# A change to a kernel

A Trainium2 kernel in raw Bass. Each change is traced through the code before it is run; then its result is given, and at the end why.

## The inputs

From the reference program:

~~~python
D_MODEL = 1024
BATCH = 1
SEQ = 1024
DEPTH = 1
DEC_BATCH = 8
DEC_SEQ = 8
PAST_LEN = 2048
PAGE_SIZE = 128
ATTN_HEADS = 8
HEAD_DIM = 64
ATTN_WIDTH = ATTN_HEADS * HEAD_DIM
N_KV_HEADS = 2
KV_GROUP = ATTN_HEADS // N_KV_HEADS
IDX_HEADS = 8
IDX_DIM = 64
INDEX_TOPK = 256
ROPE_THETA = 500000.0
Q_BLOCK = 128
CONV_CH = D_MODEL - ATTN_WIDTH
CONV_WIDTH = 31
D_FF = 4 * D_MODEL
RMS_EPS = 1e-6
LN_EPS = 1e-5
IN_SIZES = (ATTN_WIDTH, N_KV_HEADS * HEAD_DIM, N_KV_HEADS * HEAD_DIM,
            IDX_HEADS * IDX_DIM, IDX_DIM, IDX_HEADS, CONV_CH, CONV_CH)
D_IN = sum(IN_SIZES)
kernel_name = 'hymba_conformer_dsa_decoder_step'
_drawn_inputs = setup_inputs
def setup_inputs(seed: int = 0) -> dict:
    key = jax.random.key(seed)
    ks = jax.random.split(key, 24)
    n_pages = PAST_LEN // PAGE_SIZE
    n_used = DEC_BATCH * n_pages
    n_pool = n_used + n_used // 4
    nrm = jax.random.normal
    f32 = jnp.float32
    page_table = jax.random.permutation(ks[0], n_pool)[:n_used].reshape(DEC_BATCH, n_pages).astype(jnp.int32)
    return {
        'x_prompt': nrm(ks[1], (BATCH, SEQ, D_MODEL), f32),
        'x_sample': nrm(ks[2], (DEC_BATCH, DEC_SEQ, D_MODEL), f32),
        'cache_k': nrm(ks[3], (DEPTH, n_pool, PAGE_SIZE, N_KV_HEADS, HEAD_DIM), f32),
        'cache_v': nrm(ks[4], (DEPTH, n_pool, PAGE_SIZE, N_KV_HEADS, HEAD_DIM), f32),
        'cache_idx_k': nrm(ks[5], (DEPTH, n_pool, PAGE_SIZE, IDX_DIM), f32),
        'state_conv': 0.5 * nrm(ks[6], (DEPTH, DEC_BATCH, CONV_WIDTH - 1, CONV_CH), f32),
        'page_table': page_table,
        'norm_mix_pre': 1.0 + 0.05 * nrm(ks[7], (DEPTH, D_MODEL), f32),
        'w_in': nrm(ks[8], (DEPTH, D_MODEL, D_IN), f32) * D_MODEL ** -0.5,
        'conv_dw_w': nrm(ks[9], (DEPTH, CONV_WIDTH, CONV_CH), f32) * CONV_WIDTH ** -0.5,
        'conv_dw_b': 0.02 * nrm(ks[10], (DEPTH, CONV_CH), f32),
        'conv_ln_g': 1.0 + 0.05 * nrm(ks[11], (DEPTH, CONV_CH), f32),
        'conv_ln_b': 0.02 * nrm(ks[12], (DEPTH, CONV_CH), f32),
        'w_out': nrm(ks[13], (DEPTH, ATTN_WIDTH + CONV_CH, D_MODEL), f32) * (ATTN_WIDTH + CONV_CH) ** -0.5,
        'norm_mix_post': 1.0 + 0.05 * nrm(ks[14], (DEPTH, D_MODEL), f32),
        'norm_mlp_pre': 1.0 + 0.05 * nrm(ks[15], (DEPTH, D_MODEL), f32),
        'w_up': nrm(ks[16], (DEPTH, D_MODEL, D_FF), f32) * D_MODEL ** -0.5,
        'w_down': nrm(ks[17], (DEPTH, D_FF, D_MODEL), f32) * D_FF ** -0.5,
        'norm_mlp_post': 1.0 + 0.05 * nrm(ks[18], (DEPTH, D_MODEL), f32),
    }
def setup_inputs(seed=0):
    import zlib
    import numpy as np
    out = dict(_drawn_inputs(seed))
    spreads = {}
    factors = {'conv_ln_b': 3.777}
    for name, (base, spread) in spreads.items():
        noise = np.random.default_rng([zlib.crc32(name.encode()), seed]).standard_normal(out[name].shape)
        drawn = base * np.exp(spread * noise) if base else spread * noise
        out[name] = __import__('jax').numpy.asarray(drawn.astype(out[name].dtype))
    for name, factor in factors.items():
        out[name] = (out[name] * factor).astype(out[name].dtype)
    return out
~~~

## The kernel

This version passes the check below. Parts that the changes do not touch are left out, as marked.

~~~python
from contextlib import ExitStack
import numpy as np
import concourse.bass as bass
from concourse import mybir
F32 = mybir.dt.float32
BF16 = mybir.dt.bfloat16
U32 = mybir.dt.uint32
I32 = mybir.dt.int32
ALU = mybir.AluOpType
ACT = mybir.ActivationFunctionType
AX_X = mybir.AxisListType.X
P = 128
D = 1024
KC = D // P
SEQ = 1024
NB = 8
NT = 8
T = SEQ + NB * NT
RT = SEQ // P + 1
PAST = 2048
PAGE = 128
NPG = PAST // PAGE
RUN = PAST // P
KEYS = PAST + NT
HD = 64
NH = 8
NKV = 2
GRP = NH // NKV
TOPK = 256
CCH = 512
CC = CCH // P
CW = 31
# ... lines 33 to 40 left out
SCALE = HD ** -0.5
# ... lines 42 to 51 left out
SEL_BLOCKS = [i for i in range(SEQ // P) if P * (i + 1) > TOPK]
# ... lines 53 to 57 left out
SC_COLS = _o
MK_OFF = [P * (i * (i + 1) // 2) for i in range(SEQ // P)]
MK_COLS = P * (SEQ // P) * (SEQ // P + 1) // 2
# ... lines 61 to 67 stand in the diff
        ps = whole.enter_context(nc.psum_tensor("ps", [P, 8, 512], F32))
        bank = [ps[:, i, :] for i in range(8)]
        def sb_in(stack, name, shape, dt=F32):
            return stack.enter_context(nc.sbuf_tensor(name, shape, dt))
        def sem(name):
            return whole.enter_context(nc.semaphore(name))
        m = {}
        m["identf"] = sb_in(whole, "identf", [P, P])
        m["identb"] = sb_in(whole, "identb", [P, P], BF16)
        m["moT"] = sb_in(whole, "moT", [P, KC, T])
        m["gvec"] = sb_in(whole, "gvec", [P, 2 * KC + CC * 3])
# ... lines 79 to 82 left out
        with ExitStack() as qkv:
# ... lines 84 to 99 left out
            with ExitStack() as st:
# ... lines 101 to 103 left out
                with ExitStack() as s2:
                    phase_project(nc, s2, sem, sb_in, ps, bank, m, a, out)
                with ExitStack() as s2:
                    phase_select(nc, s2, sem, sb_in, ps, bank, m, a, out)
            with ExitStack() as st:
                phase_attend(nc, st, sem, sb_in, ps, bank, m, a, out)
        with ExitStack() as st:
            phase_out_mlp(nc, st, sem, sb_in, ps, bank, m, a, out)
def phase_project(nc, st, sem, sb_in, ps, bank, m, a, out):
    identf, hT, wring, gvec, neghalf = m["identf"], m["hT"], m["wring"], m["gvec"], m["neghalf"]
# ... lines 114 to 154 left out
    s_te = sem("p_te")
# ... lines 156 to 170 left out
    s_s = sem("p_s")
# ... lines 172 to 202 left out
    with nc.Block() as block:
        @block.sync
        def _(sp):
# ... lines 206 to 231 left out
        def _(pool):
# ... lines 233 to 296 left out
        def _(act):
            def sum_squares(i):
# ... lines 299 to 302 left out
                nc.scalar.activation(square[0:n, :], x[0:n, i % XB, :], ACT.Square,
                                     accum_out=ssq[0:n, i:i + 1]).then_inc(s_sq, 1)
            def normalise(i):
                n = rows_of(i)
                act.wait_ge(s_rs, i + 1)
                nc.scalar.activation(x[0:n, i % XB, :], x[0:n, i % XB, :], ACT.Copy,
                                     scale=rstd[0:n, i:i + 1]).then_inc(s_xn, 1)
# ... lines 310 to 351 left out
        def _(pe):
# ... lines 353 to 438 left out
        def _(dve):
# ... lines 440 to 449 left out
            def take_t(u):
# ... lines 451 to 455 left out
                if g == 0 and i == RT - 1:
                    dve.wait_ge(s_zero, 1)
                    for h2 in range(2):
                        for b2 in range(2):
                            rows = src[h2 * HD:(h2 + 1) * HD, :, :].rearrange("p c (r b t) -> p r c b t", b=2, t=NT)
# ... lines 461 to 471 left out
                elif g == 1:
                    nc.vector.tensor_copy(kiH[0:HD, cols], src[0:HD, 0, :])
                    nc.vector.tensor_copy(kiH[HD:P, cols], src[0:HD, 0, :])
                    if i == RT - 1:
                        rows = src[0:HD, 0, :].rearrange("p (r b t) -> p r b t", b=2, t=NT)
                        for b2 in range(2):
                            nc.vector.tensor_copy(kiN[b2 * HD:(b2 + 1) * HD, :, :], rows[:, :, b2, :])
                    last = nc.vector.tensor_copy(m["kT"][:, cols], src[:, 1, :])
# ... lines 480 to 501 left out
            for k, (i, h) in enumerate(steps):
# ... lines 503 to 506 left out
                if h == 0:
                    nc.vector.tensor_scalar(o, relus[:, k % 2, 0:n], w, None, ALU.mult).then_inc(s_acc, 1)
                else:
                    dve.wait_ge(s_acc, k)
                    nc.vector.scalar_tensor_tensor(out=o, in0=relus[:, k % 2, 0:n], scalar=w, in1=o,
                                                   op0=ALU.mult, op1=ALU.add).then_inc(s_acc, 1)
# ... lines 513 to 524 left out
def convolution(nc, m, s_cv):
    conv, u, dw, gvec = m["moT"][:, CC:KC, :], m["u"], m["dw"], m["gvec"]
    taps = [0]
    def convolve(dve, n):
        for k in range(taps[0], min(taps[0] + n, DVE_CC * CW)):
            c, j = divmod(k, CW)
            o, src = conv[:, c, 0:SEQ], u[:, c, j:j + SEQ]
            if j == 0:
                nc.vector.tensor_scalar(o, src, dw[:, c, 0:1], gvec[:, 2 * KC + c:2 * KC + c + 1],
                                        ALU.mult, ALU.add).then_inc(s_cv, 1)
            else:
                dve.wait_ge(s_cv, k)
                nc.vector.scalar_tensor_tensor(out=o, in0=src, scalar=dw[:, c, j:j + 1], in1=o,
                                               op0=ALU.mult, op1=ALU.add).then_inc(s_cv, 1)
            taps[0] = k + 1
    return convolve
def phase_select(nc, st, sem, sb_in, ps, bank, m, a, out):
    identf, hT, wring, gvec = m["identf"], m["hT"], m["wring"], m["gvec"]
    moT, mask, maskS, scoresS = m["moT"], m["mask"], m["maskS"], m["scoresS"]
    u, us = m["u"], m["us"]
    scores = moT[:, 0:CC, :].rearrange("p c t -> p (c t)")
    conv = moT[:, CC:KC, :]
    wq = sb_in(st, "wq", [P, KC, GRP_COLS[2]])
    SROWS = NB * NT
    QC = GRP_COLS[2]
# ... lines 550 to 555 stand in the diff
    cs = sb_in(st, "csq", [P, 2, RT, HALF])
    bits = sb_in(st, "bits", [P, 32], U32)
# ... lines 558 to 576 left out
    s_c = sem("s_c")
    s_w = [sem(f"s_w{i}") for i in range(3)]
    s_h = sem("s_h")
# ... lines 580 to 585 stand in the diff
    s_cand = sem("s_cand")
    s_keep = sem("s_keep")
    s_v = sem("s_v")
    s_next = sem("s_next")
    s_t = sem("s_t")
    s_tadd = sem("s_tadd")
    s_tr = sem("s_tr")
    s_te = sem("s_te")
# ... lines 594 to 602 left out
    s_un = sem("s_un")
# ... lines 604 to 622 left out
    HEV = 2
    with nc.Block() as block:
        @block.sync
        def _(sp):
# ... lines 627 to 638 left out
            sp.wait_ge(s_te, HEV + 1)
            sp.dma_start(out["conv_p"], tail[0:HIST, 0, :]).then_inc(s_ho, 16)
            sp.wait_ge(s_te, HEV + 2)
# ... lines 642 to 645 left out
        def _(pool):
# ... lines 647 to 649 left out
            pool.wait_ge(s_c, 16 * CONSTS)
# ... lines 651 to 663 left out
            last.then_inc(s_un, 1)
            for i in range(RT):
# ... lines 666 to 668 left out
                cos = cs[0:n, 0, i, :].unsqueeze(1).broadcast_to([n, NH, HALF])
                sin = cs[0:n, 1, i, :].unsqueeze(1).broadcast_to([n, NH, HALF])
# ... lines 671 to 674 left out
                nc.gpsimd.tensor_tensor(t[0], x1, cos, ALU.mult).then_inc(s_ro, 1)
                nc.gpsimd.tensor_tensor(t[1], x2, sin, ALU.mult).then_inc(s_ro, 1)
                nc.gpsimd.tensor_tensor(t[2], x2, cos, ALU.mult).then_inc(s_ro, 1)
                nc.gpsimd.tensor_tensor(t[3], x1, sin, ALU.mult).then_inc(s_ro, 1)
                pool.wait_ge(s_ro, 5 * i + 4)
# ... lines 680 to 685 stand in the diff
                act.wait_ge(s_tr, e + 1)
                hb = NB // HEV
                nc.scalar.copy(us[:, :, e * hb:(e + 1) * hb, 0:HIST],
                               bank[e].rearrange("p (c r) -> p c r", c=CC)[:, :, 0:hb * HIST].rearrange(
                                   "p c (b r) -> p c b r", b=hb)).then_inc(s_te, 1)
            def take_turn(i):
                n = rows_of(i)
                act.wait_ge(s_tq, i + 1)
                nc.scalar.activation(m["qT"][:, :, i * P:i * P + n],
                                     bank[i % 2].rearrange("p (c t) -> p c t", c=4)[:, :, 0:n], ACT.Copy,
                                     scale=SCALE).then_inc(s_tqe, 1)
            def take_q(i):
# ... lines 698 to 701 left out
                nc.scalar.copy(z[0:n, i % 3, :], bank[2 + i % 6][0:n, 0:QC]).then_inc(s_ze, 1)
            def take_u(q):
# ... lines 704 to 706 left out
                b0 = 2 + 2 * (q % 3)
# ... lines 708 to 715 left out
            for it in range(BITS):
                act.wait_ge(s_cand, it + 1)
                for j in ACT_SETS:
                    n, sc, mk = sets[j]
                    last = nc.scalar.activation(mk, sc, ACT.Sign, bias=cand[0:n, j:j + 1].bitcast(F32),
                                                accum_out=count[0:n, j:j + 1])
# ... lines 722 to 748 left out
        def _(pe):
# ... lines 750 to 809 left out
        def _(dve):
# ... lines 811 to 823 left out
            def count_all(which, against, op):
                for j in which:
                    n, sc, mk = sets[j]
                    last = nc.vector.tensor_scalar(mk, sc, against[0:n, j:j + 1].bitcast(F32), None, op, ALU.add,
                                                   accum_out=count[0:n, j:j + 1])
# ... lines 829 to 883 left out
            nc.vector.tensor_scalar(need[:], count[:], -1.0, float(TOPK), ALU.mult, ALU.add).then_inc(s_t, 1)
            dve.wait_ge(s_t, 1)
            dve.wait_ge(s_u, len(uunits))
            for q, j in enumerate(TIE_ORDER):
# ... lines 888 to 893 left out
                last.then_inc(s_t, 1)
                dve.wait_ge(s_t, 3 * q + 2)
                nc.vector.tensor_tensor_scan(order[0:n, 0:w], tie[q % 2][0:n, 0:w], tie[q % 2][0:n, 0:w], 0.0, ALU.add,
                                             ALU.max).then_inc(s_t, 1)
                dve.wait_ge(s_t, 3 * q + 3)
                nc.vector.scalar_tensor_tensor(out=tie[q % 2][0:n, 0:w], in0=order[0:n, 0:w], scalar=need[0:n, j:j + 1],
                                               in1=tie[q % 2][0:n, 0:w], op0=ALU.is_le, op1=ALU.mult).then_inc(s_t, 1)
                dve.wait_ge(s_t, 3 * q + 4)
                for s, dst, _ in tie_parts(j):
# ... lines 903 to 936 stand in the diff
    s_c = sem("a_c")
    s_vn = sem("a_vn")
# ... lines 939 to 941 left out
    s_vp = [sem(f"a_vp{i}") for i in range(2)]
    s_s = sem("a_s")
    s_m = sem("a_m")
    s_p = sem("a_p")
    s_t = sem("a_t")
# ... lines 947 to 955 stand in the diff
    s_sm = sem("a_sm")
    s_sp = sem("a_sp")
# ... lines 958 to 961 left out
    s_sa = sem("a_sa")
    s_sx = sem("a_sx")
# ... lines 964 to 970 stand in the diff
    s_var = sem("a_var")
    s_ve = sem("a_ve")
    s_rs = sem("a_rs")
    s_dg = sem("a_dg")
    s_bc = sem("a_bc")
    s_nm = sem("a_nm")
# ... lines 977 to 984 stand in the diff
    with nc.Block() as block:
        @block.sync
        def _(sp):
            sp.dma_start(ones[:], a["ones"]).then_inc(s_c, 16)
            for b in range(NB):
                sp.dma_start(vnew[:, b, :], v[b * NT:(b + 1) * NT, RT - 1, :]).then_inc(s_vn, 16)
        @block.gpsimd
        def _(pool):
            def load(cache, dst, b, s):
                pool.indirect_dma_start(out=dst, out_offset=None,
# ... lines 995 to 1005 stand in the diff
                r = rows_of(tiles[-1])
                if r < P:
                    nc.gpsimd.tensor_tensor(lnv[0:r, 1, tiles[-1]:tiles[-1] + 1], lnv[0:r, 0, tiles[-1]:tiles[-1] + 1],
                                            neghalf[0:r, :], ALU.pow)
                    tiles = tiles[:-1]
                cols = slice(tiles[0], tiles[-1] + 1)
                nc.gpsimd.tensor_tensor(lnv[:, 1, cols], lnv[:, 0, cols], neghalf[:].broadcast_to([P, len(tiles)]),
                                        ALU.pow).then_inc(s_rs, 1)
            def load_keys(pr):
# ... lines 1015 to 1044 stand in the diff
                    inverse_sigma(k - 1)
        @block.scalar
        def _(act):
# ... lines 1048 to 1085 stand in the diff
                if b >= 2 and q == 0:
                    act.wait_ge(s_ss, b // 2)
                nc.scalar.copy(kpT[:, b % 2, q * 512:(q + 1) * 512], bank[5 + e % 2]).then_inc(s_ke, 1)
            def squares(n):
# ... lines 1090 to 1093 left out
                nc.scalar.activation(sq[:, :, 0:w], conv[:, :, t0:t0 + w], ACT.Square).then_inc(s_sq, 1)
            def swish(n):
                t0, w = TCH[n]
                act.wait_ge(s_nm, n + 1)
                for c in range(CC):
# ... lines 1099 to 1101 left out
                    y = conv[:, c, t0:t0 + w]
                    g, b = gvec[:, 2 * KC + CC + c:2 * KC + CC + c + 1], gvec[:, 2 * KC + 2 * CC + c:2 * KC + 2 * CC + c + 1]
                    nc.scalar.activation(gate[:, q % CC, 0:w], y, ACT.Sigmoid, scale=g, bias=b)
                    nc.scalar.activation(y, y, ACT.Identity, scale=g, bias=b).then_inc(s_y, 1)
            def exponentials(k):
                act.wait_ge(s_sm, k + 1)
                if k >= 1:
# ... lines 1109 to 1114 stand in the diff
            for e in range(PT + 2):
                take_pages(e)
            exponentials(0)
# ... lines 1118 to 1127 left out
                if k >= 1:
                    swish(k - 1)
        @block.tensor
# ... lines 1131 to 1147 stand in the diff
                    for b in range(nb):
# ... lines 1149 to 1181 stand in the diff
                    pe.wait_ge(s_kp[b % 2], 16 * (b // 2 + 1))
                    if e >= 2:
                        pe.wait_ge(s_ke, e - 1)
                    if e % PT < 2 and pr >= 2:
                        pe.wait_ge(s_se, SP_TURNS * (pr - 1))
                    for j in range(4):
                        last = nc.tensor.transpose(bank[5 + e % 2][:, j * P:(j + 1) * P],
                                                   kpage[:, b % 2, (4 * q + j) * P:(4 * q + j + 1) * P],
                                                   identf[:])
# ... lines 1191 to 1205 left out
            def turn_probabilities(pr):
                pe.wait_ge(s_sp, pr + 1)
                pe.wait_ge(s_ke, PT * min(pr + 2, NPAIR))
                for q in range(SP_TURNS):
# ... lines 1210 to 1212 left out
                    for j in range(4 * q, min(4 * q + 4, NPG + 1)):
                        w = P if j < NPG else NT
                        last = nc.tensor.transpose(bank[5 + e % 2][0:w, (j % 4) * P:(j % 4 + 1) * P],
                                                   probS[:, j * P:j * P + w], identf[:])
                    last.then_inc(s_st, 1)
            def pair_values(pr):
                pe.wait_ge(s_se, SP_TURNS * (pr + 1))
                pe.wait_ge(s_vp[pr % 2], 16 * 2 * (pr // 2 + 1))
                if pr >= 1:
                    pe.wait_ge(s_cen, pr)
# ... lines 1223 to 1238 stand in the diff
                for c in range(CC):
                    last = nc.tensor.matmul(ln_wide[:, 0:w], ones[:], conv[:, c, t0:t0 + w],
                                            start=(c == 0), stop=(c == CC - 1))
                last.then_inc(s_sum, 1)
            def row_squares(n):
                pe.wait_ge(s_sq, n + 1)
                pe.wait_ge(s_sn, n + 2)
                for q, i in enumerate(ln_tiles[n]):
# ... lines 1247 to 1251 left out
            def spread_sigma(n):
                pe.wait_ge(s_dg, n + 1)
                for q, i in enumerate(ln_tiles[n]):
                    r = rows_of(i)
                    last = nc.tensor.matmul(ln_wide[:, q * P:q * P + r], ones[0:r, :], spread[0:r, q, 0:r],
# ... lines 1257 to 1263 stand in the diff
            for half in range(2):
                turn_pages(0, half)
            pair_scores(0)
            for half in range(2):
                turn_pages(1, half)
            for k in range(NPAIR):
# ... lines 1270 to 1280 left out
                nc.tensor.transpose(bank[7][:, P:2 * P], aoS[:, k % 2, :], identf[:]).then_inc(s_sa, 1)
# ... lines 1282 to 1284 left out
                    pe.wait_ge(s_sf, 2 * (k + 1))
                    spread_sigma(k - 1)
# ... lines 1287 to 1311 stand in the diff
                    if j >= 4:
                        dve.wait_ge(s_p, j - 3)
# ... lines 1314 to 1327 stand in the diff
                nc.vector.tensor_copy(bq[rows, :, kv, :, :].rearrange("p b g t -> p g b t"),
                                      qT[rows, :, SEQ:T].rearrange("p g (b t) -> p g b t", t=NT)).then_inc(s_bq, 1)
            def normalise(n):
                t0, w = TCH[n]
                dve.wait_ge(s_bc, n + 1)
                nc.vector.tensor_tensor(conv[:, :, t0:t0 + w], conv[:, :, t0:t0 + w],
                                        ln_wide[:, 0:w].unsqueeze(1).broadcast_to([P, CC, w]),
                                        ALU.mult).then_inc(s_nm, 1)
# ... lines 1336 to 1361 left out
            def swish_product(n):
                t0, w = TCH[n]
                for c in range(CC):
# ... lines 1365 to 1367 left out
                    nc.vector.tensor_tensor(y, y, gate[:, q % CC, 0:w], ALU.mult).then_inc(s_done, 1)
            def maximum(k):
                dve.wait_ge(s_ss, k + 1)
                nc.vector.tensor_reduce(sm[:, 0, k:k + 1], ps[:, 0:5, :].rearrange("p b n -> p (b n)")[:, 0:KEYS],
                                        AX_X, ALU.max, negate=True).then_inc(s_sm, 1)
            maximum(0)
            convolve(dve, DVE_CC * CW)
            for k in range(NPAIR):
                for q in range(SP_TURNS):
                    e = SP_TURNS * k + q
                    dve.wait_ge(s_st, e + 1)
# ... lines 1379 to 1385 stand in the diff
                                          bank[5 + e % 2].rearrange("p (b t) -> p b t", t=P)[0:w, 0:nj, :]
                                          ).then_inc(s_se, 1)
# ... lines 1388 to 1397 left out
                nc.vector.tensor_scalar(aoS[:, k % 2, :], bank[7][:, 0:P], sm[:, 2, k:k + 1], None,
                                        ALU.mult).then_inc(s_sn, 1)
                dve.wait_ge(s_sa, k + 1)
                for kv in range(NKV):
                    rows = slice(kv * HD, (kv + 1) * HD)
# ... lines 1403 to 1405 left out
                    nc.vector.tensor_copy(dst, src[:, :, kv, :, :]).then_inc(s_sf, 1)
# ... lines 1407 to 1411 left out
def phase_out_mlp(nc, st, sem, sb_in, ps, bank, m, a, out):
    identf, moT, gvec, neghalf = m["identf"], m["moT"], m["gvec"], m["neghalf"]
# ... lines 1414 to 1445 left out
    s_o = sem("o_o")
# ... lines 1447 to 1456 left out
    s_t = sem("o_t")
# ... lines 1458 to 1494 left out
    with nc.Block() as block:
        @block.sync
        def _(sp):
            def load(n, par, src, w):
                if not (isinstance(n, int) and n < 2):
                    sp.wait_ge(s_wlo, n - 1)
                sp.dma_start(wraw[:, par, :].rearrange("p (k n) -> p k n", n=w), src).then_inc(s_raw[par], 16)
# ... lines 1502 to 1527 left out
        def _(pool):
            def low(n, par, slot_of):
# ... lines 1530 to 1563 left out
        def _(act):
# ... lines 1565 to 1583 left out
            for s in range(RT + 2):
                if s < RT:
# ... lines 1586 to 1589 left out
                    nc.scalar.activation(y[0:r, s % 2, :], both(s)[0:r, :], ACT.Square,
                                         accum_out=stat[0:r, 0, 0, s:s + 1]).then_inc(s_q, 1)
                if 1 <= s <= RT:
# ... lines 1593 to 1596 left out
                    nc.scalar.activation(hrow[0:r, i % 2, :], x2[0:r, i, :], ACT.Square,
                                         accum_out=stat[0:r, 1, 0, i:i + 1]).then_inc(s_q2, 1)
                    act.wait_ge(s_r2, i + 1)
                    nc.scalar.activation(hrow[0:r, i % 2, :], x2[0:r, i, :], ACT.Copy,
                                         scale=stat[0:r, 1, 2, i:i + 1]).then_inc(s_hr, 1)
# ... lines 1602 to 1628 left out
            for i in range(RT):
# ... lines 1630 to 1633 left out
                nc.scalar.activation(hrow3[0:r, i % 2, :], both(i)[0:r, :], ACT.Square,
                                     accum_out=stat[0:r, 2, 0, i:i + 1]).then_inc(s_fq, 1)
        @block.tensor
        def _(pe):
            def product(o, wparts, xparts, first, last):
# ... lines 1639 to 1792 left out
    for pr in range(NB // 2):
# ... lines 1794 to 1865 left out
~~~

## The check

Each version is built for the chip and then run in the instruction-level simulator with its race detector on. The run must end, and the outputs must be finite and agree with the reference within bounds. A version can fail by a data race, a semaphore race, a deadlock, NaN or inf, wrong values, a read of memory that it has not written, or a refusal by the build. The simulator fills memory that was never written with NaN and refuses most reads of bytes that still belong to an earlier tile.

## Change 1, to the kernel above

~~~diff
--- before.py
+++ after.py
@@ -61,7 +61,7 @@
 ACT_SETS = (2, 5, 6)
 SIDE_PACE = 2.0
 DVE_CC = CC - 1
-CONV_PROMPT = (0, 0, 1, 1, 1, 2, 2, 2)
+CONV_PROMPT = (0, 0, 0, 0, 1, 1, 1, 2)
 NSET = len(SEL_BLOCKS) + 1
 def build(nc, a, out):
     with ExitStack() as whole:
@@ -550,6 +550,7 @@
     gate = sb_in(st, "gate", [P, 2, 384])
     unew = sb_in(st, "unew", [P, CC, SROWS])
     hist = sb_in(st, "hist", [NB * HIST // 2, 2, CCH])
+    tapS = sb_in(st, "tapS", [P, CC, NB, NT])
     tail = hist
     z = sb_in(st, "zq", [P, 3, QC])
     rt = sb_in(st, "rtq", [P, 2, 4, NH * HALF])
@@ -580,6 +581,7 @@
     s_ho = sem("s_ho")
     s_dw = sem("s_dw")
     s_cv = m["s_cv"] = sem("s_cv")
+    s_cs = sem("s_cs")
     s_init = sem("s_init")
     s_cnt = sem("s_cnt")
     s_acnt = sem("s_acnt")
@@ -680,6 +682,19 @@
                 nc.gpsimd.tensor_tensor(x1, t[0], t[1], ALU.subtract).then_inc(s_ro, 1)
                 pool.wait_ge(s_ro, 5 * i + 5)
                 nc.gpsimd.tensor_tensor(x2, t[2], t[3], ALU.add).then_inc(s_rot, 1)
+            pool.wait_ge(s_dw, 16)
+            pool.wait_ge(s_te, HEV)
+            pool.wait_ge(s_un, 1)
+            o = conv[:, :, SEQ:T].rearrange("p c (b t) -> p c b t", t=NT)
+            spread4 = lambda x: x.unsqueeze(2).unsqueeze(3).broadcast_to([P, CC, NB, NT])
+            for j in range(CW):
+                if j >= 1:
+                    pool.wait_ge(s_cs, 2 * j)
+                nc.gpsimd.tensor_tensor(tapS[:], us[:, :, :, j:j + NT], spread4(m["dw"][:, :, j]),
+                                        ALU.mult).then_inc(s_cs, 1)
+                pool.wait_ge(s_cs, 2 * j + 1)
+                nc.gpsimd.tensor_tensor(o, tapS[:], spread4(gvec[:, 2 * KC:2 * KC + CC]) if j == 0 else o,
+                                        ALU.add).then_inc(s_cs, 1)
         @block.scalar
         def _(act):
             def take_history(e):
@@ -903,34 +918,43 @@
                     last = nc.vector.tensor_tensor(dst, dst, shaped(j, tie[q % 2], s), ALU.add)
                 last.then_inc(s_tadd, 1)
 def phase_attend(nc, st, sem, sb_in, ps, bank, m, a, out):
-    gvec, neghalf, u, us, dw, s_cv = m["gvec"], m["neghalf"], m["u"], m["us"], m["dw"], m["s_cv"]
+    gvec, neghalf, u, dw, s_cv = m["gvec"], m["neghalf"], m["u"], m["dw"], m["s_cv"]
     conv = m["moT"][:, CC:KC, :]
     identf, identb, moT, mask, maskS = m["identf"], m["identb"], m["moT"], m["mask"], m["maskS"]
     qT, kT, v, repb = m["qT"], m["kT"], m["v"], m["repb"]
     NPAIR = NB // 2
     NBLK = SEQ // P
+    F32R = mybir.dt.float32r
     mx = sb_in(st, "mx", [P, 4])
     rsum = sb_in(st, "rsum", [P, 2, NH])
     rinv = sb_in(st, "rinv", [P, 2, NH])
-    ao = sb_in(st, "ao", [P, 2, GRP, NKV, HD])
     page_row = m["page_row"]
     kpage = sb_in(st, "kpage", [P, 2, RUN * P])
-    vpage = sb_in(st, "vpage", [P, 2, 2, RUN * P])
+    vpage0 = sb_in(st, "vpage0", [P, 2, RUN * P])
     kpT = sb_in(st, "kpT", [P, 2, PAST])
     vnew = sb_in(st, "vnew", [NT, NB, P])
     bq = sb_in(st, "bq", [P, NB, NKV, GRP, NT])
     probS = sb_in(st, "probS", [P, KEYS])
-    probST = sb_in(st, "probST", [P, NPG + 1, P])
+    late = sb_in(st, "late", [P, 2 * NKV * SEQ])
     sm = sb_in(st, "sm", [P, 3, NPAIR])
     aoS = sb_in(st, "aoS", [P, 2, P])
     ones = sb_in(st, "ones", [P, P])
-    tapS = sb_in(st, "tapS", [P, 2, CC, NB, NT])
     lnv = sb_in(st, "lnv", [P, 2, RT])
-    spread = sb_in(st, "spread", [P, 3, P])
-    gate = sb_in(st, "gate_ln", [P, CC, 384])
+    rwide = sb_in(st, "rwide", [P, GRP * P])
+    with ExitStack() as prompt:
+        qS = sb_in(prompt, "qS", [P, 2, NKV, GRP, P], F32R)
+        kH = sb_in(prompt, "kH", [P, NKV, SEQ], F32R)
+        kL = sb_in(prompt, "kL", [P, NKV, SEQ], F32R)
+    with ExitStack() as sample:
+        vpage1 = sb_in(sample, "vpage1", [P, 2, RUN * P])
+    vpage = [vpage0, vpage1]
     prob = kpT[:].rearrange("p s n -> p (s n)")[:, 0:3 * SEQ].rearrange("p (s n) -> p s n", s=3)
-    probT = probST[:].rearrange("p j t -> p (j t)")[:, 0:2 * SEQ].rearrange("p (s b t) -> p s b t", s=2, b=NBLK)
-    product = probS[:, 0:2 * SEQ].rearrange("p (s t) -> p s t", s=2)
+    probT = late[:].rearrange("p (s k b t) -> p s k b t", s=2, k=NKV, b=NBLK)
+    NST = (NPG + 1) * P
+    probST = late[:, 0:NST].rearrange("p (j t) -> p j t", t=P)
+    gate = late[:, NST:NST + CC * 384].rearrange("p (c t) -> p c t", c=CC)
+    spread = late[:, NST + CC * 384:NST + CC * 384 + 3 * P].rearrange("p (q t) -> p q t", t=P)
+    product = probS[:, 0:SEQ]
     sq = u[:, :, 0:384]
     ln_wide = bank[7][:, 0:384]
     ln_var = bank[7][:, 384:384 + RT]
@@ -947,9 +971,12 @@
     s_e = sem("a_e")
     s_o = sem("a_o")
     s_ri = sem("a_ri")
-    s_ao = sem("a_ao")
-    s_at = sem("a_at")
     s_am = sem("a_am")
+    s_kh = sem("a_kh")
+    s_kz = sem("a_kz")
+    s_kl = sem("a_kl")
+    s_qh = sem("a_qh")
+    s_ql = sem("a_ql")
     s_kt = sem("a_kt")
     s_ke = sem("a_ke")
     s_ss = sem("a_ss")
@@ -964,7 +991,6 @@
     s_sf = sem("a_sf")
     s_cp = sem("a_cp")
     s_ca = sem("a_ca")
-    s_cs = sem("a_cs")
     s_sum = sem("a_sum")
     s_cen = sem("a_cen")
     s_sq = sem("a_sq")
@@ -977,8 +1003,17 @@
     s_y = sem("a_y")
     s_done = sem("a_done")
     heads = [(i, g, kv) for i in reversed(range(NBLK)) for g in range(GRP) for kv in range(NKV)]
-    turns = [(j, b0, min(4, i + 1 - b0)) for j, (i, g, kv) in enumerate(heads) for b0 in range(0, i + 1, 4)]
-    turns_before = [len([1 for t in turns if t[0] < j]) for j in range(len(heads) + 1)]
+    NHD = len(heads)
+    WIDE = 10
+    turns, first_turn, wide_turn = [], [], []
+    for j in range(NHD + 3):
+        if 1 <= j <= NHD:
+            first_turn.append(len(turns))
+            turns += [(j - 1, b0, min(4, heads[j - 1][0] + 1 - b0)) for b0 in range(0, heads[j - 1][0] + 1, 4)]
+        if j >= WIDE and (j - WIDE) % NH == 0:
+            wide_turn.append(len(turns))
+            turns.append((j, 0, 0))
+    head_turns = [[e for e, t in enumerate(turns) if t[0] == j and t[2]] for j in range(NHD)]
     SP_TURNS = (NPG + 1 + 3) // 4
     PT = 2 * NPG // 4
     ln_tiles = [[i for i in range(RT) if t0 <= i * P < t0 + w] for t0, w in TCH]
@@ -995,11 +1030,14 @@
                                         in_=cache.rearrange("a (q r) c -> (a q) (r c)", r=RUN),
                                         in_offset=bass.IndirectOffsetOnAxis(ap=page_row[:, b:b + 1], axis=0)
                                         ).then_inc(s, 16)
+            for kv in range(NKV):
+                nc.gpsimd.memset(kL[(1 - kv) * HD:(2 - kv) * HD, kv, :].bitcast(F32), 0.0).then_inc(s_kz, 1)
+            pool.wait_ge(s_kz, NKV)
             nc.gpsimd.memset(bq[:], 0.0).then_inc(s_z, 1)
             for b in range(2):
                 load(a["cache_k"], kpage[:, b, :], b, s_kp[b])
-            for b in range(4):
-                load(a["cache_v"], vpage[:, b // 2, b % 2, :], b, s_vp[b // 2])
+            for b in range(2):
+                load(a["cache_v"], vpage0[:, b, :], b, s_vp[0])
             def inverse_sigma(n):
                 pool.wait_ge(s_ve, n + 1)
                 tiles = ln_tiles[n]
@@ -1015,30 +1053,25 @@
                 for b in (2 * pr, 2 * pr + 1):
                     pool.wait_ge(s_kt, NPG // 4 * (b - 1))
                     load(a["cache_k"], kpage[:, b % 2, :], b, s_kp[b % 2])
-            for j in range(CW):
-                o = conv[:, CC - 1, 0:SEQ]
-                pool.wait_ge(s_cp, j + 1)
-                if j == 0:
-                    nc.gpsimd.tensor_copy(o, product[:, 0, :]).then_inc(s_ca, 1)
-                else:
-                    pool.wait_ge(s_ca, j)
-                    nc.gpsimd.tensor_tensor(o, o, product[:, j % 2, :], ALU.add).then_inc(s_ca, 1)
-            o = conv[:, :, SEQ:T].rearrange("p c (b t) -> p c b t", t=NT)
-            bias = gvec[:, 2 * KC:2 * KC + CC]
-            spread4 = lambda x: x.unsqueeze(2).unsqueeze(3).broadcast_to([P, CC, NB, NT])
-            for j in range(CW):
-                tap = tapS[:, j % 2, :, :, :]
-                if j >= 2:
-                    pool.wait_ge(s_cs, 2 * j - 2)
-                nc.gpsimd.tensor_tensor(tap, us[:, :, :, j:j + NT], spread4(dw[:, :, j]), ALU.mult).then_inc(s_cs, 1)
-                pool.wait_ge(s_cs, 2 * j + 1)
-                nc.gpsimd.tensor_tensor(o, tap, spread4(bias) if j == 0 else o, ALU.add).then_inc(s_cs, 1)
+            c = CC - 1
+            o = conv[:, c, 0:SEQ]
+            nc.gpsimd.tensor_scalar(o, u[:, c, 0:SEQ], dw[:, c, 0:1], gvec[:, 2 * KC + c:2 * KC + c + 1],
+                                    ALU.mult, ALU.add).then_inc(s_ca, 1)
+            for j in range(1, CW):
+                pool.wait_ge(s_ca, j)
+                nc.gpsimd.tensor_scalar(product, u[:, c, j:j + SEQ], dw[:, c, j:j + 1], 0.0,
+                                        ALU.mult, ALU.add).then_inc(s_cp, 1)
+                pool.wait_ge(s_cp, j)
+                nc.gpsimd.tensor_tensor(o, o, product, ALU.add).then_inc(s_ca, 1)
+            pool.wait_ge(s_s, NHD)
+            for b in (2, 3):
+                load(a["cache_v"], vpage1[:, b % 2, :], b, s_vp[1])
             load_keys(1)
             for k in range(NPAIR):
                 if 1 <= k < NPAIR - 1:
                     pool.wait_ge(s_so, k)
                     for b in (2 * k + 2, 2 * k + 3):
-                        load(a["cache_v"], vpage[:, (k + 1) % 2, b % 2, :], b, s_vp[(k + 1) % 2])
+                        load(a["cache_v"], vpage[(k + 1) % 2][:, b % 2, :], b, s_vp[(k + 1) % 2])
                 if k + 2 < NPAIR:
                     load_keys(k + 2)
                 if k >= 1:
@@ -1048,38 +1081,47 @@
             def take_turn(e):
                 j, b0, nb = turns[e]
                 act.wait_ge(s_t, e + 1)
-                if j >= 2:
-                    act.wait_ge(s_o, j - 1)
-                nc.scalar.copy(probT[:, j % 2, b0:b0 + nb, :],
+                if j >= 4:
+                    act.wait_ge(s_o, j // 2 - 1)
+                nc.scalar.copy(probT[:, j // 2 % 2, j % 2, b0:b0 + nb, :],
                                bank[4 + e % 2].rearrange("p (b t) -> p b t", t=P)[:, 0:nb, :]).then_inc(s_e, 1)
-            def tap_product(j):
-                if j == 0:
-                    act.wait_ge(s_c, 16)
-                if j >= 2:
-                    act.wait_ge(s_ca, j - 1)
-                c = CC - 1
-                nc.scalar.activation(product[:, j % 2, :], u[:, c, j:j + SEQ], ACT.Identity,
-                                     scale=dw[:, c, j:j + 1],
-                                     bias=gvec[:, 2 * KC + c:2 * KC + c + 1] if j == 0 else 0.0).then_inc(s_cp, 1)
-            for j, (i, g, kv) in enumerate(heads):
-                n = P * (i + 1)
-                act.wait_ge(s_m, j + 1)
-                if j >= 3:
-                    act.wait_ge(s_t, turns_before[j - 2])
-                r = j // NH
-                if j % NH == 0 and r >= 2:
-                    act.wait_ge(s_ri, r - 1)
-                nc.scalar.activation(prob[:, j % 3, 0:n],
-                                     ps[:, 2 * (j % 2):2 * (j % 2) + 2, :].rearrange("p b n -> p (b n)")[:, 0:n],
-                                     ACT.Exp, bias=mx[:, j % 4:j % 4 + 1],
-                                     accum_out=rsum[:, r % 2, g * NKV + kv:g * NKV + kv + 1]).then_inc(s_p, 1)
-                if j >= 1:
-                    for e in range(turns_before[j - 1], turns_before[j]):
+            def take_wide(r):
+                act.wait_ge(s_t, wide_turn[r] + 1)
+                if r >= 1:
+                    act.wait_ge(s_am, r)
+                nc.scalar.copy(rwide[:], bank[4 + wide_turn[r] % 2]).then_inc(s_e, 1)
+            def query_high(r):
+                i = heads[r * NH][0]
+                if r >= 2:
+                    act.wait_ge(s_s, NH * (r - 1))
+                for kv in range(NKV):
+                    rows = slice(kv * HD, (kv + 1) * HD)
+                    nc.scalar.copy(qS[rows, r % 2, kv, :, :], qT[rows, :, i * P:(i + 1) * P]).then_inc(s_qh, 1)
+            query_high(0)
+            for kv in range(NKV):
+                for half in (kv, 1 - kv):
+                    nc.scalar.copy(kH[half * HD:(half + 1) * HD, kv, :], kT[kv * HD:(kv + 1) * HD, 0:SEQ]).then_inc(s_kh, 1)
+            for j in range(NHD + 3):
+                if j < NHD:
+                    i, g, kv = heads[j]
+                    n = P * (i + 1)
+                    act.wait_ge(s_m, j + 1)
+                    if j >= 3:
+                        act.wait_ge(s_t, head_turns[j - 3][-1] + 1)
+                    r = j // NH
+                    if j % NH == 0 and r >= 2:
+                        act.wait_ge(s_ri, r - 1)
+                    nc.scalar.activation(prob[:, j % 3, 0:n],
+                                         ps[:, 2 * (j % 2):2 * (j % 2) + 2, :].rearrange("p b n -> p (b n)")[:, 0:n],
+                                         ACT.Exp, bias=mx[:, j % 4:j % 4 + 1],
+                                         accum_out=rsum[:, r % 2, g * NKV + kv:g * NKV + kv + 1]).then_inc(s_p, 1)
+                    if j % NH == 2 and r + 1 < NBLK:
+                        query_high(r + 1)
+                if 1 <= j <= NHD:
+                    for e in head_turns[j - 1]:
                         take_turn(e)
-                if 1 <= j <= CW:
-                    tap_product(j - 1)
-            for e in range(turns_before[len(heads) - 1], len(turns)):
-                take_turn(e)
+                if j >= WIDE and (j - WIDE) % NH == 0:
+                    take_wide((j - WIDE) // NH)
             def take_pages(e):
                 act.wait_ge(s_kt, e + 1)
                 b, q = e // (NPG // 4), e % (NPG // 4)
@@ -1109,6 +1151,7 @@
                     act.wait_ge(s_st, SP_TURNS * k)
                 else:
                     act.wait_ge(s_ca, CW)
+                    act.wait_ge(s_e, len(turns))
                 nc.scalar.activation(probS[:], ps[:, 0:5, :].rearrange("p b n -> p (b n)")[:, 0:KEYS], ACT.Exp,
                                      bias=sm[:, 0, k:k + 1], accum_out=sm[:, 1, k:k + 1]).then_inc(s_sp, 1)
             act.wait_ge(s_t, len(turns))
@@ -1131,17 +1174,20 @@
         def _(pe):
             def scores(j):
                 i, g, kv = heads[j]
+                if j % NH == 0:
+                    pe.wait_ge(s_ql, 2 * (j // NH + 1))
                 if j >= 2:
                     pe.wait_ge(s_p, j - 1)
+                q = qS[:, j // NH % 2, kv, g, :]
                 for c, (s, n) in enumerate(key_chunks(P * (i + 1))):
                     o = bank[2 * (j % 2) + c][:, 0:n]
                     nc.tensor.matmul(o, identb[:], mask[:, MK_OFF[i] + s:MK_OFF[i] + s + n], start=True, stop=False)
-                    last = nc.tensor.matmul(o, qT[kv * HD:(kv + 1) * HD, g, i * P:(i + 1) * P],
-                                            kT[kv * HD:(kv + 1) * HD, s:s + n], start=False, stop=True)
+                    nc.tensor.matmul(o, q, kH[:, kv, s:s + n], start=False, stop=False)
+                    last = nc.tensor.matmul(o, q, kL[:, kv, s:s + n], start=False, stop=True)
                 last.then_inc(s_s, 1)
             def turn(j):
                 pe.wait_ge(s_p, j + 1)
-                for e in range(turns_before[j], turns_before[j + 1]):
+                for e in head_turns[j]:
                     _, b0, nb = turns[e]
                     if e >= 2:
                         pe.wait_ge(s_e, e - 1)
@@ -1149,33 +1195,40 @@
                         last = nc.tensor.transpose(bank[4 + e % 2][:, b * P:(b + 1) * P],
                                                    prob[:, j % 3, (b0 + b) * P:(b0 + b + 1) * P], identf[:])
                     last.then_inc(s_t, 1)
-            def values(j):
-                i, g, kv = heads[j]
-                pe.wait_ge(s_e, turns_before[j + 1])
-                r = j // NH
-                if j % NH == 0 and r >= 2:
+            def values(pair):
+                i, g, _ = heads[2 * pair]
+                pe.wait_ge(s_e, head_turns[2 * pair + 1][-1] + 1)
+                r = pair // GRP
+                if g == 0 and r >= 2:
                     pe.wait_ge(s_am, r - 1)
-                h = g * NKV + kv
                 for b in range(i + 1):
-                    last = nc.tensor.matmul(bank[6 + r % 2][:, h * HD:(h + 1) * HD], probT[:, j % 2, b, :],
-                                            v[:, b, kv * HD:(kv + 1) * HD], start=(b == 0), stop=(b == i))
+                    for kv in range(NKV):
+                        last = nc.tensor.matmul(bank[6 + r % 2][kv * HD:(kv + 1) * HD, g * P:(g + 1) * P],
+                                                v[:, b, kv * HD:(kv + 1) * HD], probT[:, pair % 2, kv, b, :],
+                                                start=(b == 0), stop=(b == i))
                 last.then_inc(s_o, 1)
-            def turn_out(r):
-                pe.wait_ge(s_ao, r + 1)
+            def widen(r):
+                e = wide_turn[r]
+                pe.wait_ge(s_ri, r + 1)
+                pe.wait_ge(s_e, e - 1)
                 for g in range(GRP):
-                    last = nc.tensor.transpose(bank[6 + r % 2][:, g * P:(g + 1) * P],
-                                               ao[:, r % 2, g, :, :].rearrange("p k d -> p (k d)"), identf[:])
-                last.then_inc(s_at, 1)
-            for j in range(len(heads) + 2):
-                if j < len(heads):
+                    for kv in range(NKV):
+                        h = g * NKV + kv
+                        last = nc.tensor.matmul(bank[4 + e % 2][kv * HD:(kv + 1) * HD, g * P:(g + 1) * P],
+                                                rinv[:, r % 2, h:h + 1].broadcast_to([P, HD]), identf[:],
+                                                start=True, stop=True)
+                last.then_inc(s_t, 1)
+            pe.wait_ge(s_kh, 2 * NKV)
+            pe.wait_ge(s_kl, NKV)
+            for j in range(NHD + 3):
+                if j < NHD:
                     scores(j)
-                if 1 <= j <= len(heads):
+                if 1 <= j <= NHD:
                     turn(j - 1)
-                if j >= 2:
-                    values(j - 2)
-                    if (j - 2) % NH == 2 and (j - 2) // NH >= 1:
-                        turn_out((j - 2) // NH - 1)
-            turn_out(NBLK - 1)
+                if j >= 3 and j % 2 == 1:
+                    values((j - 3) // 2)
+                if j >= WIDE and (j - WIDE) % NH == 0:
+                    widen((j - WIDE) // NH)
             def turn_pages(pr, half):
                 for e in range(PT * pr + PT // 2 * half, PT * pr + PT // 2 * (half + 1)):
                     b, q = e // (NPG // 4), e % (NPG // 4)
@@ -1223,16 +1276,16 @@
                 for b2 in range(2):
                     for j in range(NPG + 1):
                         w = P if j < NPG else NT
-                        vals = vpage[:, pr % 2, b2, j * P:(j + 1) * P] if j < NPG else vnew[:, 2 * pr + b2, :]
+                        vals = vpage[pr % 2][:, b2, j * P:(j + 1) * P] if j < NPG else vnew[:, 2 * pr + b2, :]
                         last = nc.tensor.matmul(bank[7][b2 * HD:(b2 + 1) * HD, 0:P],
                                                 probST[0:w, j, b2 * HD:(b2 + 1) * HD], vals,
                                                 start=(j == 0), stop=(j == NPG))
                 last.then_inc(s_so, 1)
             def channel_sums(n):
                 t0, w = TCH[n]
+                pe.wait_ge(s_c, 16)
                 pe.wait_ge(s_cv, DVE_CC * CW)
                 pe.wait_ge(s_ca, CW)
-                pe.wait_ge(s_cs, 2 * CW)
                 pe.wait_ge(s_sf, 2 * (n + 1))
                 if n >= 1:
                     pe.wait_ge(s_nm, n)
@@ -1257,7 +1310,7 @@
                                             start=True, stop=True)
                 last.then_inc(s_bc, 1)
             pe.wait_ge(s_e, len(turns))
-            pe.wait_ge(s_p, len(heads))
+            pe.wait_ge(s_p, NHD)
             pe.wait_ge(s_am, NBLK)
             pe.wait_ge(s_bq, 2)
             pe.wait_ge(s_vn, 16 * NB)
@@ -1287,25 +1340,32 @@
         @block.vector
         def _(dve):
             convolve = m["convolve"]
-            def finish(r):
+            def invert(r):
                 dve.wait_ge(s_p, NH * (r + 1))
                 nc.vector.reciprocal(rinv[:, r % 2, :], rsum[:, r % 2, :]).then_inc(s_ri, 1)
-                dve.wait_ge(s_ri, r + 1)
-                dve.wait_ge(s_o, NH * (r + 1))
-                if r >= 2:
-                    dve.wait_ge(s_at, r - 1)
-                nc.vector.tensor_tensor(ao[:, r % 2, :, :, :].rearrange("p g k d -> p (g k) d"),
-                                        bank[6 + r % 2].rearrange("p (h d) -> p h d", d=HD),
-                                        rinv[:, r % 2, :].unsqueeze(2).broadcast_to([P, NH, HD]),
-                                        ALU.mult).then_inc(s_ao, 1)
             def place(r):
                 i = heads[r * NH][0]
-                dve.wait_ge(s_at, r + 1)
-                nc.vector.tensor_copy(moT[:, 0:GRP, i * P:(i + 1) * P],
-                                      bank[6 + r % 2].rearrange("p (g t) -> p g t", t=P)).then_inc(s_am, 1)
-            dve.wait_ge(s_c, 16)
-            for j in range(len(heads) + 2):
-                if j < len(heads):
+                dve.wait_ge(s_e, wide_turn[r] + 1)
+                dve.wait_ge(s_o, GRP * (r + 1))
+                nc.vector.tensor_tensor(moT[:, 0:GRP, i * P:(i + 1) * P],
+                                        bank[6 + r % 2].rearrange("p (g t) -> p g t", t=P),
+                                        rwide[:].rearrange("p (g t) -> p g t", t=P), ALU.mult).then_inc(s_am, 1)
+            def query_low(r):
+                i = heads[r * NH][0]
+                for kv in range(NKV):
+                    rows, low = slice(kv * HD, (kv + 1) * HD), slice((1 - kv) * HD, (2 - kv) * HD)
+                    dve.wait_ge(s_qh, NKV * r + kv + 1)
+                    nc.vector.tensor_tensor(qS[low, r % 2, kv, :, :], qT[rows, :, i * P:(i + 1) * P],
+                                            qS[rows, r % 2, kv, :, :], ALU.subtract).then_inc(s_ql, 1)
+            dve.wait_ge(s_kz, NKV)
+            query_low(0)
+            for kv in range(NKV):
+                rows = slice(kv * HD, (kv + 1) * HD)
+                dve.wait_ge(s_kh, 2 * kv + 1)
+                nc.vector.tensor_tensor(kL[rows, kv, :], kT[rows, 0:SEQ], kH[rows, kv, :],
+                                        ALU.subtract).then_inc(s_kl, 1)
+            for j in range(NHD + 6):
+                if j < NHD:
                     i, g, kv = heads[j]
                     n = P * (i + 1)
                     dve.wait_ge(s_s, j + 1)
@@ -1314,14 +1374,13 @@
                     nc.vector.tensor_reduce(mx[:, j % 4:j % 4 + 1],
                                             ps[:, 2 * (j % 2):2 * (j % 2) + 2, :].rearrange("p b n -> p (b n)")[:, 0:n],
                                             AX_X, ALU.max, negate=True).then_inc(s_m, 1)
+                    if j % NH == 3 and j // NH + 1 < NBLK:
+                        query_low(j // NH + 1)
                     convolve(dve, CONV_PROMPT[i])
-                if j >= 2:
-                    if (j - 2) % NH == 1 and (j - 2) // NH >= 1:
-                        finish((j - 2) // NH - 1)
-                    if (j - 2) % NH == 4 and (j - 2) // NH >= 1:
-                        place((j - 2) // NH - 1)
-            finish(NBLK - 1)
-            place(NBLK - 1)
+                if j >= 8 and j % NH == 0:
+                    invert(j // NH - 1)
+                if j >= 12 and j % NH == 4:
+                    place(j // NH - 1)
             dve.wait_ge(s_z, 1)
             for kv in range(NKV):
                 rows = slice(kv * HD, (kv + 1) * HD)
@@ -1379,7 +1438,7 @@
                     if q == 0 and k >= 1:
                         dve.wait_ge(s_so, k)
                     if e == 0:
-                        dve.wait_ge(s_o, len(heads))
+                        dve.wait_ge(s_o, NHD // NKV)
                     nj = min(4, NPG + 1 - 4 * q)
                     w = P if nj > 1 else NT
                     nc.vector.tensor_copy(probST[0:w, 4 * q:4 * q + nj, :],
~~~

### Trace

1. The diff in order:
 - `CONV_PROMPT` changes.
 - `tapS` and `s_cs` move to phase_select, and the sample taps run there on the pool queue.
 - phase_attend drops `ao`, and `vpage` becomes `vpage0`/`vpage1`. `late` carries `probT`, `probST`, `gate` and `spread`. `rwide` is new.
 - `qS`, `kH`, `kL` (F32R) share an address range with `vpage1`.
 - `s_ao`, `s_at` go; `s_kh`, `s_kz`, `s_kl`, `s_qh`, `s_ql` come.
 - `turns` gains wide entries.
 - Pool computes channel 3's taps alone and delays the `vpage1` loads.
 - ACT gains `query_high`, `take_wide`; PE gains split scores, paired `values`, `widen`; DVE gains `invert`, `query_low` and a rewritten `place`.
 - The `s_c` wait moves to `channel_sums`.

2. Conv pacing. The DVE taps in the prompt loop are 8·(0+0+0+0+1+1+1+2)=40. `convolve(dve, DVE_CC * CW)` caps at 93 and finishes the rest. `s_cv` still ends at 93.

3. Sample taps. Is `tapS` overwritten while read? At j=0 the product makes `s_cs`=1 and the add 2. At j=15 the product waits 30. At j=30 it waits 60, and the end is 62. Each wait covers the preceding instruction. The reads of `us` reach 30+8=38 columns. They wait for `s_te` HEV (history), `s_un` and `s_dw`. The pool's lines before `s_un` are left out, so the new columns' writer is not printed. The output `conv[:, :, SEQ:T]` lies in chunks CC to KC, away from `scores` in 0 to CC. The next phase has its own Block.

4. `late`. probT needs 2·2·8·128=4096 columns. probST takes 0–2175, gate 2176–3711, spread 3712–4095: exactly 4096. Can DVE write probST while PE reads probT? At e==0 it waits `s_o` ≥ `NHD // NKV`=32, and `values` runs at j=3,5,…,65, which is 32 increments. The later gate and spread writes follow this through the sums chain.

5. Address sharing. qS is 8 KiB, kH 8, kL 8, vpage1 16, so vpage1 lands over qS and kH. Its loads follow `pool.wait_ge(s_s, NHD)`. The last score matmuls read qS and kH before that count. The writers of qS and kH, and DVE's reads of them, precede PE through `s_ql`, `s_kh`, `s_kl`. The handles are used after their ExitStack closes, yet instructions carry plain addresses and vpage1 is written whole before it is read. The order holds. Page counts: pairs 0 and 2 use vpage0, pairs 1 and 3 vpage1, so `s_vp` needs 32 then 64, and each gets that.

6. Score arithmetic. For kv=0, qS rows 0–63 hold qh and rows 64–127 ql. kH holds kh in both halves, so the first product gives (qh+ql)·kh. kL holds kl in rows 0–63 and memset zeros in 64–127, giving qh·kl. Only ql·kl is missing, which is tiny. kL's halves have separate writers; DVE waits `s_kz` and PE waits `s_kl`, so PE is after both. Both subtract inputs start in one quadrant. An F32R group opened by a bf16 mask product accumulates in fp32 PSUM with a single first_mm.

7. qS slots. `query_high(r)` for r≥2 waits `s_s` ≥ 8(r−1), so round r−2 is done. r=2 is issued at j=10 and waits 8; r=7 at j=50 waits 48. DVE `query_low` at j=8r+3 waits for the `s_qh` made at ACT j=8r+2, whose Exp needs only `s_m` 8r+3. PE reaches scores(8r+8) afterwards and waits `s_ql` 2(r+2). There is no cycle.

8. Turns. `range(NHD + 3)` ends at j=66, and wide entries sit at 10, 18, …, 66: eight. PE issues turn, values, widen; ACT takes the turns then the wide one, so the `s_t` and `s_e` orders agree. Bank 4+e%2 is reused after `s_e` ≥ e−1 in both `turn` and `widen`. Is prob's slot j%3 free? Exp waits for the last turn of head j−3; wide entries carry nb=0 and are filtered from `head_turns`.

9. probT slots. Head j≥4 waits `s_o` ≥ j//2−1: j=4 waits 1, j=63 waits 30. ACT takes head 2p at iteration 2p+1, while `values(p-2)` is issued at PE iteration 2p−1, waiting for head 2p−3 taken at ACT 2p−2. It progresses.

10. `values` in PSUM. The two kv groups interleave in one bank, which would be destructive in one quadrant: the Trainium skill (PSUM page) says first_mm clears bits over bank × written quadrants. Outputs are partitions 0–63 and 64–127, so the quadrants are disjoint. A later g clears bits over earlier columns but not data, and those groups are finished. The product v.T @ probT lands as (kv,hd) × t, the layout moT needs.

11. `widen`. rinv broadcast to [128,64] times identity gives rinv[t] in every row. rinv is written at DVE j=8r+8 and read at PE j=8r+10 after `s_ri`. Is rinv reused early? Before `invert(r)`, DVE ran `place(r-2)`, which waited for ACT's copy of that widen. rwide is rewritten after `s_am` ≥ r. `place(7)` falls at j=68 inside NHD+6=70, and waits `s_e` of the wide turn and `s_o` 4(r+1). Bank 6+r%2 returns after `s_am` ≥ r−1. place takes one PSUM and one SBUF input, which is legal.

12. Pool channel 3. `s_ca` is 1 after the first op and 31=CW at the end. Each product waits `s_ca` j and each add waits `s_cp` j. `exponentials(0)` waits `s_ca` CW before overwriting probS; `channel_sums` waits it too. u becomes `sq` only after the sums.

13. Removed waits. `s_c` now guards `ones` at PE in `channel_sums`, ahead of `row_squares` and `spread_sigma`. The sample phase on PE still waits `s_e` for all turns, `s_p` NHD and `s_am` 8. The sum in attend grows about 4 KiB; the total cannot be formed from the printed lines.

14. Forecast: the orders, counts and layouts close. The riskiest access is the vpage1 load over qS and kH, closed by `pool.wait_ge(s_s, NHD)`. What remains is space, the builder's view of F32R operands and the unprinted `us` writer. A pass is expected.

Verdict before the run: it passes the check (chance of passing: 74 in 100).

### Result

The version passed the check. It also gave the right result on a Trainium2 chip.

## Why change 1 passed

A near version failed with a data race:

~~~text
RaceCondition: Single-core race (core 0)
READ(ones) without proper synchronization with prior op WRITE(ones) that updates a_c to 16, but this READ only waited on a_c >= 0. The prior op is SDMA packets on HWDGE queue of SP (qSPDynamicHW) engines 0,1,2,3,4,5,6,7,8,9,10,11,12,13,14,15 (#68 on engine 0).
Prior Instruction I-3281 :  SP DMACopy out=[dt.float32@ones_set:[[128, 128], [1, 128]]] in=[dt.float32@in_ones_set:[[128, 128], [1, 128]]] queue=qSPDynamicHW mode=Copy oob_is_err=True cce_op=AluOpType.bypass single_packet=False ant_dge_precooked=True  update:S[a_c]+=16
[cut]
~~~

From that version to this one:

~~~diff
--- before.py
+++ after.py
@@ -1284,4 +1284,5 @@
             def channel_sums(n):
                 t0, w = TCH[n]
+                pe.wait_ge(s_c, 16)
                 pe.wait_ge(s_cv, DVE_CC * CW)
                 pe.wait_ge(s_ca, CW)
~~~

It could most easily have broken at the load of `ones`. SP issues `sp.dma_start(ones[:], a["ones"]).then_inc(s_c, 16)`. The change removes DVE's `dve.wait_ge(s_c, 16)` before the head loop and ACT's wait inside `tap_product`.

In the earlier passing kernel PE inherited the order: DVE waited before its prompt work, and PE later waited `pe.wait_ge(s_am, NBLK)`. ACT's wait also reached PE, through `s_cp`, Pool and `s_ca`. After the change neither chain passes through `s_c`.

The new `pe.wait_ge(s_c, 16)` in `channel_sums` is the only printed line that restores it, directly on the engine that reads `ones`. The near version lacks just that line. Its message says the READ "only waited on a_c >= 0" against the SP copy I-3281. The reading instruction is cut; likely it is the matmul in `channel_sums`.

The deciding rule is in the message and the Trainium skill (DMA page): only the full count of 16 shows that the data landed. PE's wait on `s_vn`, for later SP loads, is no substitute, since that page says completion is not FIFO per issuing engine.

The trace in hindsight. The forecast was right. Step 13 decided it: it named `s_c` as moved to PE in `channel_sums`, though it did not trace the old DVE and ACT chains, and step 14 ranked the `vpage1` load as riskier.

Step 7 is false at "whose Exp needs only `s_m` 8r+3": from j=3 on, Exp also waits `head_turns[j - 3][-1] + 1` on `s_t`. For j=8r+2 that turn is of head 8r−1, issued on PE before `scores(8r+8)`, so no cycle follows.

Steps 12 and 13 rest partly on left-out lines: the start of `squares`, part of `row_squares`, and the calls that order the sums. Step 3 leaves the `us` writer unprinted. The result settles that writer, the space and the F32R operands.

To carry over. When a change removes one engine's wait on a load's semaphore, list the other engines that read that buffer through a chain from that wait, and find a wait for the full 16 that still precedes each read.
